# A change to a kernel

A Trainium2 kernel in raw Bass. Each change is traced through the code before it is run; then its result is given, and at the end why.

## The inputs

From the reference program:

~~~python
D_MODEL = 1024
BATCH = 1
SEQ = 256
DEPTH = 2
DEC_BATCH = 8
DEC_SEQ = 1
PAST_LEN = 256
PAGE_SIZE = 128
N_HEADS = 4
HEAD_DIM = 64
V_DIM = 2 * HEAD_DIM
QK_W = N_HEADS * 2 * HEAD_DIM
ATTN_W = N_HEADS * V_DIM
POOL_WINDOWS = (2, 4, 8, 16)
N_POOL_GROUPS = len(POOL_WINDOWS)
POOL_W = D_MODEL // 2
POOL_GROUP_W = POOL_W // N_POOL_GROUPS
POOL_BUF = max(POOL_WINDOWS) - 1
N_BRANCH = 2
IN_COLS = 2 * QK_W + ATTN_W + POOL_W + N_BRANCH * D_MODEL
N_BUCKETS = 32
MAX_DISTANCE = 128
D_FF = 2816
N_EXPERTS = 8
TOP_K = 2
D_EXPERT = 3584
N_DENSE = (DEPTH + 1) // 2
N_MOE = DEPTH // 2
Q_BLOCK = 128
EPS = 1e-6
kernel_name = "hybrid_diffattn_pool_gated_decoder_step"
F32 = jnp.float32
_drawn_inputs = setup_inputs
def setup_inputs(seed: int = 0) -> dict:
    key = jax.random.key(seed)
    ks = iter(jax.random.split(key, 40))
    def nrm(shape, scale):
        return jax.random.normal(next(ks), shape, F32) * scale
    n_pages = PAST_LEN // PAGE_SIZE
    n_used = DEC_BATCH * n_pages
    n_phys = n_used + max(1, n_used // 4)
    perm = jax.random.permutation(next(ks), n_phys)
    page_table = perm[:n_used].reshape(DEC_BATCH, n_pages).astype(jnp.int32)
    D = D_MODEL
    return {
        "x_prompt": nrm((BATCH, SEQ, D), 1.0),
        "x_sample": nrm((DEC_BATCH, DEC_SEQ, D), 1.0),
        "c_prompt": nrm((BATCH, D), 1.0),
        "c_sample": nrm((DEC_BATCH, D), 1.0),
        "cache_k": nrm((DEPTH, n_phys, PAGE_SIZE, N_HEADS, 2, HEAD_DIM), 1.0),
        "cache_v": nrm((DEPTH, n_phys, PAGE_SIZE, N_HEADS, V_DIM), 1.0),
        "state_pool": nrm((DEPTH, DEC_BATCH, POOL_BUF, POOL_W), 1.0),
        "page_table": page_table,
        "rel_bias": nrm((N_BUCKETS, N_HEADS), 0.5),
        "w_ada": nrm((DEPTH, D, 6 * D), 0.5 * D ** -0.5),
        "b_ada": nrm((DEPTH, 6 * D), 0.02),
        "g_mix": 1.0 + nrm((DEPTH, D), 0.02),
        "g_ffn": 1.0 + nrm((DEPTH, D), 0.02),
        "w_in": nrm((DEPTH, D, IN_COLS), D ** -0.5),
        "q_norm": 1.0 + nrm((DEPTH, 2, HEAD_DIM), 0.02),
        "k_norm": 1.0 + nrm((DEPTH, 2, HEAD_DIM), 0.02),
        "diff_lambda": nrm((DEPTH, 4, HEAD_DIM), 0.1),
        "subln": 1.0 + nrm((DEPTH, V_DIM), 0.02),
        "w_pool": nrm((DEPTH, N_POOL_GROUPS, POOL_GROUP_W, POOL_GROUP_W), POOL_GROUP_W ** -0.5),
        "pool_scale": 1.0 + nrm((DEPTH, POOL_W), 0.1),
        "w_branch": nrm((DEPTH, ATTN_W + POOL_W, D), (ATTN_W) ** -0.5),
        "w_out": nrm((DEPTH, D, D), D ** -0.5),
        "w_ff_gate": nrm((N_DENSE, D, D_FF), D ** -0.5),
        "w_ff_up": nrm((N_DENSE, D, D_FF), D ** -0.5),
        "w_ff_down": nrm((N_DENSE, D_FF, D), D_FF ** -0.5),
        "w_router": nrm((N_MOE, D, N_EXPERTS), D ** -0.5),
        "w_exp_gate": nrm((N_MOE, N_EXPERTS, D, D_EXPERT), D ** -0.5),
        "w_exp_up": nrm((N_MOE, N_EXPERTS, D, D_EXPERT), D ** -0.5),
        "w_exp_down": nrm((N_MOE, N_EXPERTS, D_EXPERT, D), D_EXPERT ** -0.5),
    }
def setup_inputs(seed=0):
    import zlib
    import numpy as np
    out = dict(_drawn_inputs(seed))
    spreads = {}
    factors = {'g_mix': 2.958,
     'g_ffn': 4.344,
     'q_norm': 7.171,
     'k_norm': 3.015,
     'diff_lambda': 2.977,
     'subln': 6.955}
    for name, (base, spread) in spreads.items():
        noise = np.random.default_rng([zlib.crc32(name.encode()), seed]).standard_normal(out[name].shape)
        drawn = base * np.exp(spread * noise) if base else spread * noise
        out[name] = __import__('jax').numpy.asarray(drawn.astype(out[name].dtype))
    for name, factor in factors.items():
        out[name] = (out[name] * factor).astype(out[name].dtype)
    return out
~~~

## The kernel

This version passes the check below. Parts that the changes do not touch are left out, as marked.

~~~python
from collections import namedtuple
from contextlib import ExitStack
import numpy as np
import concourse.bass as bass
from concourse import mybir
F32 = mybir.dt.float32
I32 = mybir.dt.int32
ALU = mybir.AluOpType
ACT = mybir.ActivationFunctionType
AX = mybir.AxisListType
P = 128
LAYERS = 2
D = 1024
DC = D // P
S = 256
NS = 8
T = S + NS
NC = 1 + NS
# ... lines 19 to 33 left out
E = 8
CAP = 96
BODY = 7
BODIES = FE // P // BODY
WIDE = BODY * P
SLICE = WIDE // 4
TILES = CAP // 32
TURNS = E * BODIES
# ... lines 42 to 61 left out
    half = BUCKETS // 2
# ... lines 63 to 65 left out
def constants():
    c = np.zeros((P, CW), np.float32)
    def put(name, a):
# ... lines 69 to 88 left out
    put("slot", np.tile(np.arange(CAP), (P, 1)))
    put("slot_col", np.arange(P).reshape(P, 1) % 32 + 32 * np.arange(TILES).reshape(1, TILES))
    put("first", np.tile(np.arange(8, 0, -1), (P, 1)))
# ... lines 92 to 94 left out
    put("fold", np.tile(np.eye(32)[:, 0:E], (4, 1)))
# ... lines 96 to 99 left out
    put("inv", np.tile(i.reshape(1, 64), (P, 1)))
# ... lines 101 to 103 left out
        self.engine, self.sem, self.n = engine, sem, 0
# ... lines 105 to 108 left out
def build(nc, A, O, const_in):
    ctx = ExitStack()
    with ctx:
# ... lines 112 to 115 left out
        bank = [ctx.enter_context(nc.psum_tensor(f"bank{i}", [P, 512], F32)) for i in range(8)]
# ... lines 117 to 121 left out
        mod = sb("mod", [P, 48, NC])
# ... lines 123 to 135 left out
        zeros = sb("zeros", [P, 256])
# ... lines 137 to 144 left out
        def layout(parts, at=0):
# ... lines 146 to 157 left out
        def const(name, rows=P):
            return cst[0:rows, CO[name][0]:CO[name][1]]
        ident, ones, halves, before = const("ident"), const("ones"), const("halves"), const("before")
        inv_count = const("inv").rearrange("p (g t) -> p g t", g=H)
        PRO = layout([("x_tok", [P, 2, D]), ("xs_tok", [NS, D]), ("c_tok", [NC, D]), ("c_act", [NC, D]),
# ... lines 163 to 165 left out
        ATT = layout([("q_raw", [P, H, T]), ("qz", [P, 2, H, S]), ("q_s", [P, H, NS]), ("kT", [P, H, T]),
                      ("vT", [P, H, T]), ("u_ext", [P, H, BUF + S]), ("u_s", [P, H, NS]), ("u_last", [P, H, 23]),
                      ("yT", [P, H, T]), ("gate", [P, GC, T]), ("v_tok", [P, 2, 512]), ("k_tok", [P, 2, 512]),
# ... lines 169 to 173 left out
        oT = ATT["q_raw"]
        q_wide = [ATT["gate"].rearrange("p a b -> p (a b)")[:, 8 * T:8 * T + 2048].rearrange("p (b n) -> p b n", b=4),
                  sq[:, :, :].rearrange("p a b -> p (a b)")[:, 0:2048].rearrange("p (b n) -> p b n", b=4)]
        o_sq = ATT["prob"].rearrange("p a b -> p (a b)")[:, 0:2 * T].rearrange("p (a b) -> p a b", a=2)
        scr_a = sq[:, :, :].rearrange("p a b -> p (a b)")[:, 0:4 * 271].rearrange("p (g t) -> p g t", g=4)
# ... lines 179 to 189 stand in the diff
        x_tok_s = flat["silu"][0:NS, 0:D]
        gate_tok = flat["act"][:, 0:D]
        gate_tok_s = flat["h_tok"][0:NS, 2 * D:3 * D]
        picked = [[v[:, i * D:(i + 1) * D] for i in range(2)] + [flat["h_tok"][0:NS, j * D:(j + 1) * D]]
                  for j, v in enumerate((hT_flat, sq_flat))]
# ... lines 195 to 200 stand in the diff
        def slot(s):
            if s < RING:
                return ring[:, s, :, :]
            return extra[:, s - RING, :].rearrange("p (c n) -> p c n", c=DC)
        def wide(s):
# ... lines 206 to 212 left out
        def pair_cols(s):
            return ring[:, s:s + 2, :, :].rearrange("p s c n -> p (s c n)").rearrange("p (c n) -> p c n", c=DC)
        def pair(s):
            return ring[:, s:s + 2, :, :].rearrange("p s c n -> p s (c n)")
        h_rows = nc.dram_tensor("h_rows", [E * T, D], F32, kind="Internal").ap()
# ... lines 218 to 224 stand in the diff
                 exp_out a_ready a_mm aT_out av_mm o_out raw_s_mm raw_s_out top_s_ready exp_s_out prob_s_ready a_s_mm
                 a_s_out o_s_out o_square o_sum_mm o_root o_ready d_ready pool_mm y_ready branch_out x_new silu_out
                 act_out y_mm y_added route_mm logits_out sel_ready rank_mm routed h_got_mm h_got_out put_y_mm
                 final_mm final_out stored dve_step kv_used v_turned eps_set h_scaled pb_mm pb_out w_pool_in pooled
                 exp_two v_out_u got_ready gu_used d_used gu_mm silu_e act_e turned y_out put_ready routing_mm
                 wide_out turn_mm turn_out all_up_mm all_act_raw all_y_mm all_added all_cmb_mm all_cmb h_put
                 h_in_ready y_stored y_kept y_got scaled gate_mm gate_tok_out out_stored""".split()
# ... lines 232 to 304 left out
        def experts(dve, step, f, act_t, silu, add_f, read_mod):
# ... lines 306 to 309 left out
            dve.tensor_copy(F["wt_wide"], bank[6][:, 0:T]).then_inc(s.logits_kept, 1)
# ... lines 311 to 328 left out
            dve.tensor_tensor(F["sel"][:, 0:3, :], F["sel"][:, 0:3, :], valid.to_broadcast([P, 3, E]), ALU.mult).then_inc(s.sel_ready, 1)
# ... lines 330 to 369 left out
            dve.tensor_tensor(F["wt"], F["wt"], key, ALU.add).then_inc(s.wt_ready, 1)
            base = Step(dve, s.scaled)
# ... lines 372 to 378 left out
                    dve.scalar_tensor_tensor(out=F["put"][:, t, :], in0=bank[5][:, 0:T],
                                             scalar=const("slot_col")[:, t:t + 1], in1=F["wt_wide"],
                                             op0=ALU.is_equal, op1=ALU.mult).then_inc(s.put_ready, 1)
            def add_picked(i):
                rows = min(P, T - i * P)
                x = x_tok[:, i, :] if i < 2 else x_tok_s
                gate = gate_tok if i < 2 else gate_tok_s
                for j in range(2):
                    base(dve.scalar_tensor_tensor(out=picked[j][i], in0=picked[j][i], scalar=m[0:rows, i, j:j + 1], in1=gate,
                                                  op0=ALU.mult, op1=ALU.mult))
                    base(dve.tensor_tensor(x, x, picked[j][i], ALU.add))
            most = dve.value_load(most_i[0:1, 0:1], min_val=0, max_val=T)
            with dve.If(most < CAP + 1):
                for m_ in range(TURNS):
                    e, b = m_ // BODIES, m_ % BODIES
                    for t in range(TILES):
                        dve.wait_ge(s.silu_e, TILES * m_ + t + 1)
                        if m_:
                            dve.wait_ge(s.turned, TILES * (m_ - 1) + t + 1)
                        dve.tensor_tensor(F["act_tok"][:, t, :].rearrange("p (i n) -> p n i", i=BODY),
                                          bank[t][:, SLICE:2 * SLICE].rearrange("p (n i) -> p n i", i=BODY),
                                          F["silu_tok"][:, t, :].rearrange("p (n i) -> p n i", i=BODY),
                                          ALU.mult).then_inc(s.act_e, 1)
                    if m_ >= 2:
                        dve.wait_ge(s.d_used, BODY * (m_ - 1))
                    for t in range(TILES):
                        dve.wait_ge(s.act_e, TILES * m_ + t + 1)
                        dve.transpose(F["actT"][:, m_ % 2, t, :], F["act_tok"][:, t, :]).then_inc(s.turned, 1)
# ... lines 407 to 409 left out
                            dve.tensor_copy(dst, src[0:E, 0:T]).then_inc(s.turn_out, 1)
                    if b == 2 and e < E - 1:
                        read_rows(e + 1)
                    if e == E - 1:
                        if b == 1:
# ... lines 415 to 436 stand in the diff
                step(dve.memset(f, 0.0))
                for dst, src in ((F["rankT"], bank[7]), (F["wtT"], bank[5])):
                    dve.wait_ge(s.turn_mm, 1)
                    dve.tensor_copy(dst, src[0:E, 0:T]).then_inc(s.turn_out, 1)
                for e in range(E):
# ... lines 442 to 444 left out
                with dve.Fori(0, E) as e:
                    with dve.Fori(0, BODIES) as b:
                        n = e * BODIES + b
                        for c in range(BODY):
                            dve.wait_ge(s.silu_e, n * BODY + (c + 1))
                            if c < BODY - 1:
                                dve.wait_ge(s.all_up_mm, n * (BODY - 1) + (c + 1))
# ... lines 452 to 454 left out
                            dve.wait_ge(s.all_act_raw, n * BODY + (c + 1))
                            dve.tensor_tensor(act_t[:, c, :], act_t[:, c, :], all_cmb[:, bass.ds(e, 1), :].rearrange("p e n -> p (e n)"),
                                              ALU.mult).then_inc(s.act_e, 1)
                        for j in range(DC):
                            if j < DC - 1:
                                dve.wait_ge(s.all_y_mm, n * (DC - 1) + (j + 1))
                            else:
                                dve.wait_ge(s.d_used, n * BODY + BODY)
# ... lines 463 to 467 left out
                for i in range(3):
                    rows = min(P, T - i * P)
                    for half in range(2):
# ... lines 471 to 474 left out
                        elif i == 1:
                            r.then_inc(s.final_out, 2)
                        else:
                            r.then_inc(s.final_out, 2)
        @block.sync
        def _(sp):
            cached = []
            for n, (key, src) in enumerate(stream):
                if key[0] in PAIRED:
                    if key[2] % 2 == 0:
                        if n >= RING:
                            sp.wait_ge(s.pages_used, freed(n + 1 - RING))
                        sp.dma_start(pair_cols(n % RING), src).then_inc(page_in[n % RING], 16)
                    continue
                if n >= RING:
                    sp.wait_ge(s.pages_used, freed(n - RING))
                if key[0] != "v":
                    sp.dma_start(slot(n % RING), src).then_inc(page_in[n % RING], 16)
                    continue
                if not cached:
                    sp.wait_ge(s.inputs_in, INPUTS)
                    cached = [sp.value_load(table[0:1, i:i + 1], min_val=0, max_val=PHYS - 1) for i in range(NS * PAGES)]
                for j in range(PAGES):
                    sp.dma_start(wide(n % RING)[:, 512 * j:512 * j + 512],
                                 A["cache_v"][key[1]][bass.ds(cached[PAGES * key[2] + j], 1)].rearrange(
                                     "o p h e -> (o p) (h e)")).then_inc(page_in[n % RING], 16)
            def gate_up_pages(m):
                e, b = m // BODIES, m % BODIES
                for r in range(DC):
                    for half, w in ((0, A["w_exp_gate"]), (1, A["w_exp_up"])):
                        at = eslot[2 * r + half]
                        if m:
                            sp.wait_ge(s.gu_used, DC * (m - 1) + r + 1)
                        else:
                            sp.wait_ge(s.pages_used, STRAIGHT - RING + 2 * r + 2)
                        sp.dma_start(wide(at)[:, 0:WIDE],
                                     w[0, e, r * P:(r + 1) * P, b * WIDE:(b + 1) * WIDE]).then_inc(page_in[at], 16)
            def down_pages(m):
                e, b = m // BODIES, m % BODIES
                rows = A["w_exp_down"][0, e, b * WIDE:(b + 1) * WIDE, :].rearrange("(p i) d -> p (i d)", i=BODY)
                for i in range(0, BODY, 2):
                    n = min(2, BODY - i)
                    at = eslot[2 * DC + i]
                    if m:
                        sp.wait_ge(s.d_used, BODY * (m - 1) + i + n)
                    elif at < RING:
                        sp.wait_ge(s.pages_used, STRAIGHT - RING + 2 * DC + i + n)
                    else:
                        sp.wait_ge(s.x_new, 3 * DC)
                        sp.wait_ge(s.pooled, LAYERS)
                    sp.dma_start(run(at, n), rows[:, i * D:(i + n) * D]).then_inc(page_in[at], 16)
            for m in range(TURNS):
                gate_up_pages(m)
# ... lines 528 to 537 stand in the diff
        @block.gpsimd
        def _(pool):
            rows = PRO["vec_a"], PRO["vec_b"]
            for dst, src in (
                    (rows[0][0:96, :], A["b_ada"].rearrange("l (j p) -> (l j) p", p=P)),
# ... lines 543 to 548 left out
                pool.dma_start(dst, src).then_inc(s.vectors_in, 16)
            for dst, src in (
# ... lines 551 to 554 left out
                pool.dma_start(dst, src).then_inc(s.inputs_in, 16)
            pool.wait_ge(s.eps_set, 3)
            pool.dma_start(w_route[:, :, 0:E], A["w_router"][0].rearrange("(c p) e -> p c e", p=P)).then_inc(s.inputs_in, 16)
            pool.wait_ge(s.inputs_in, INPUTS)
            page = [pool.value_load(table[0:1, i:i + 1], min_val=0, max_val=PHYS - 1) for i in range(NS * PAGES)]
            stores = 0
            for l in range(LAYERS):
                for b in range(NS):
                    pool.dma_start(O[7][l, b:b + 1, 0:BUF - 1, :], A["state_pool"][l, b:b + 1, 1:BUF, :]).then_inc(s.stored, 16)
# ... lines 564 to 570 left out
            for l in range(LAYERS):
# ... lines 572 to 583 left out
                for i in range(NS * PAGES):
                    if i == KV_RING:
                        pool.wait_ge(s.ks_ready, l + 1)
                        pool.dma_start(q_rows[NS * l:NS * l + NS, :], ATT["qs_tok"]).then_inc(s.q_kept, 16)
                        pool.wait_ge(s.q_kept, 16 * (l + 1))
                        pool.dma_start(q_wide[0], q_rows[NS * l:NS * l + 4, :].partition_broadcast(P)).then_inc(s.q_low_in, 16)
                        pool.wait_ge(s.d_ready, l + 1)
                        pool.dma_start(q_wide[1], q_rows[NS * l + 4:NS * l + NS, :].partition_broadcast(P)).then_inc(s.q_high_in, 16)
# ... lines 592 to 608 left out
                if l == 0:
                    pool.wait_ge(s.eps_set, 3)
                    for e in range(E):
                        for rows in h_rows[e * T:e * T + CAP, :], y_rows[e * CAP:(e + 1) * CAP, :]:
                            pool.dma_start(rows.rearrange("r (a n) -> r a n", a=4),
                                           zeros[0:CAP, :].unsqueeze(1).broadcast_to([CAP, 4, 256])).then_inc(s.stored, 16)
                            stores += 1
            pool.wait_ge(s.routed, 2)
            pool.wait_ge(s.tok_out, 12)
            for i in range(3):
                rows = min(P, T - i * P)
                for j in range(2):
                    pool.indirect_dma_start(h_rows, bass.IndirectOffsetOnAxis(ap=row_of[0:rows, j, i:i + 1], axis=0),
                                            FFN["h_tok"][0:rows, i, :], None).then_inc(s.h_put, 16)
# ... lines 623 to 631 left out
        def _(act):
            act.dma_start(PRO["c_tok"][0:1, :], A["c_prompt"]).then_inc(s.c_in, 16)
            act.dma_start(PRO["c_tok"][1:NC, :], A["c_sample"]).then_inc(s.c_in, 16)
            act.dma_start(cst[:, 0:2 * P], const_in[:, 0:2 * P]).then_inc(s.c_in, 16)
            act.dma_start(PRO["x_tok"], A["x_prompt"][0].rearrange("(i p) d -> p i d", p=P)).then_inc(s.tokens_in, 16)
            act.dma_start(PRO["xs_tok"], A["x_sample"].rearrange("b t d -> (b t) d")).then_inc(s.tokens_in, 16)
            act.dma_start(cst[:, 2 * P:WHOLE], const_in[:, 2 * P:WHOLE]).then_inc(s.rest_in, 16)
            act.dma_start(cst[0:NS, WHOLE:CW], const_in[0:NS, WHOLE:CW]).then_inc(s.rest_in, 16)
            act.wait_ge(s.c_in, 16 * 3)
# ... lines 641 to 645 left out
            def norm(n):
# ... lines 647 to 659 left out
                if n == 2 * LAYERS - 1:
                    act.wait_ge(s.pooled, LAYERS)
                    for i in range(3):
                        rows = min(P, T - i * P)
                        x = x_tok[:, i, :] if i < 2 else x_tok_s
                        for half in range(2):
                            act.wait_ge(s.tok_mm, 2 * i + half + 1)
                            act.copy(x[:, 512 * half:512 * half + 512], bank[2 * i + half][0:rows, :]).then_inc(s.tok_out, 1)
# ... lines 668 to 671 left out
            for l in range(LAYERS):
# ... lines 673 to 706 left out
                def read_k(i):
# ... lines 708 to 710 left out
                    act.copy(ATT["k_tok"][:, i, :], bank[7 - i][:, :]).then_inc(s.k_out, 1)
                def read_a(h):
# ... lines 713 to 715 left out
                    act.copy(ATT["aT"][:, h % 2, :], bank[h % 2][:, 0:384]).then_inc(s.aT_out, 1)
# ... lines 717 to 720 left out
                for g in range(GC):
# ... lines 722 to 727 left out
                    act.wait_ge(s.pages_used, used_up("z", l, 16 + g))
                    if g == 8:
                        act.wait_ge(s.raw_ready, NS * l + 4)
                    act.activation(ATT["gate"][:, g, :], bank[2 + g % 2][:, 0:T], ACT.Tanh, scale=0.5).then_inc(s.gate_out, 1)
# ... lines 732 to 759 left out
                if l == 0:
                    touch(ACT.Silu)
                    k = 0
                    for n in FF_GROUPS:
                        for c in range(n):
                            act.wait_ge(s.pages_used, used_up("gate", 0, k))
                            if c == 0:
                                act.wait_ge(s.act_out, k) if k else act.wait_ge(s.pooled, 1)
                            act.activation(FFN["silu"][:, c, :], bank[c % 2][:, 0:T], ACT.Silu).then_inc(s.silu_out, 1)
                            k += 1
                else:
                    touch(ACT.Exp)
                    for half in range(2):
                        act.wait_ge(s.tok_mm, 6 + half + 1)
                        for i in range(3):
                            rows = min(P, T - i * P)
                            act.copy(FFN["h_tok"][0:rows, i, :].rearrange("p (g r n) -> p r g n", g=4, r=DC)[:, 4 * half:4 * half + 4, :, :],
                                     bank[2 * i + half][0:rows, :].rearrange("p (r g n) -> p r g n", r=4, g=4)).then_inc(s.tok_out, 1)
                    act.wait_ge(s.logits_out, 1)
                    act.activation(FFN["max"][:, :, 3:4], FFN["max"][:, :, 3:4], ACT.Exp).then_inc(s.exp_two, 1)
                    touch(ACT.Silu)
                    act.wait_ge(s.routed, 1)
                    def read_y(e):
                        act.wait_ge(s.d_used, BODY * BODIES * (e + 1))
                        if e:
                            act.wait_ge(s.y_stored, 64 * e)
                        act.copy(FFN["y"][:, 0:2, :], bank[3][:, :].rearrange("p (t n) -> p t n", t=2)).then_inc(s.y_out, 1)
                        act.copy(FFN["y"][:, 2, :], bank[4][:, 0:S]).then_inc(s.y_out, 1)
                    def store_y(e):
                        act.wait_ge(s.y_out, 2 * (e + 1))
                        for q in range(4):
                            act.dma_start(y_rows[e * CAP:(e + 1) * CAP, q * S:(q + 1) * S].rearrange("(t r) n -> r t n", t=TILES),
                                          FFN["y"][32 * q:32 * q + 32, :, :]).then_inc(s.y_stored, 16)
                    def load_h(e):
                        if e == 1:
                            act.wait_ge(s.h_put, 16 * 6)
                        else:
                            act.wait_ge(s.h_got_out, TILES * e)
                        for g in range(4):
                            act.dma_start(h_in[32 * g:32 * g + 32, :, :],
                                          h_rows[e * T:e * T + CAP, g * S:(g + 1) * S].rearrange("(t r) n -> r t n", t=TILES)
                                          ).then_inc(s.h_in_ready, 16)
                    most = act.value_load(most_i[0:1, 0:1], min_val=0, max_val=T)
                    with act.If(most < CAP + 1):
                        for m in range(TURNS):
                            e, b = m // BODIES, m % BODIES
                            for t in range(TILES):
                                if t < TILES - 1:
                                    act.wait_ge(s.gu_mm, (TILES - 1) * m + t + 1)
                                else:
                                    act.wait_ge(s.gu_used, DC * (m + 1))
                                act.activation(FFN["silu_tok"][:, t, :], bank[t][:, 0:SLICE], ACT.Silu).then_inc(s.silu_e, 1)
                            if b == 0 and e:
                                read_y(e - 1)
                                store_y(e - 1)
                            if b == 1 and e < E - 1:
                                load_h(e + 1)
                            if m == 1:
# ... lines 818 to 826 stand in the diff
                                act.sem_inc(s.y_kept, 1)
                                act.wait_ge(s.routing_mm, 1)
                                act.copy(FFN["wt_wide"], bank[6][:, 0:T]).then_inc(s.wide_out, 1)
                        read_y(E - 1)
                    with act.Else():
                        with act.Fori(0, TURNS) as n:
                            for c in range(BODY):
                                act.wait_ge(s.gu_mm, n * BODY + (c + 1))
                                act.activation(FFN["silu"][:, c, :], bank[c % 2][:, 0:T], ACT.Silu).then_inc(s.silu_e, 1)
        @block.tensor
        def _(pe):
            used = [0]
# ... lines 839 to 847 left out
            def column(out, w, x, ready=None):
# ... lines 849 to 852 left out
                mm.then_inc(s.pages_used, 1)
            def modulation(l, n, b):
# ... lines 855 to 860 left out
                mm.then_inc(s.pages_used, 1)
            pe.wait_ge(s.c_in, 16 * 3)
# ... lines 863 to 869 left out
            pe.wait_ge(s.tokens_in, 16 * 2)
            for c in range(DC):
# ... lines 872 to 875 left out
                pe.transpose(bank[2 + c % 4][:, S:T], PRO["xs_tok"][:, c * P:(c + 1) * P], ident[0:NS, 0:NS]).then_inc(s.x_mm, 1)
            for n in range(4, 8):
                modulation(0, n, 0)
            pe.wait_ge(s.vectors_in, VECTORS)
            pe.transpose(bank[6][:, 0:112], PRO["vec_a"], ident[0:112, 0:112])
            pe.transpose(bank[6][:, 112:142], PRO["vec_b"], ident[0:30, 0:30]).then_inc(s.vec_mm, 1)
            def sums(n):
                if n % 2:
                    pe.wait_ge(s.sq_added, n // 2 + 1)
# ... lines 885 to 893 left out
            for n in range(8, 16):
                modulation(0, n, 0)
                if n in (13, 14):
                    if n == 13:
                        pe.wait_ge(s.inputs_in, INPUTS)
# ... lines 899 to 904 left out
            pe.wait_ge(s.rest_in, 16 * 2)
# ... lines 906 to 915 left out
            for l in range(LAYERS):
# ... lines 917 to 922 left out
                def z(i):
# ... lines 924 to 940 left out
                    mm.then_inc(s.pages_used, 1)
# ... lines 942 to 971 left out
                def values(b):
# ... lines 973 to 985 left out
                    mm.then_inc(s.pages_used, 1)
# ... lines 987 to 1080 left out
                for j in range(8):
# ... lines 1082 to 1086 left out
                    mm.then_inc(s.pages_used, 1)
                out_bank = (0, 1, 6)
                for j in range(8):
# ... lines 1090 to 1096 left out
                    mm.then_inc(s.pages_used, 1)
# ... lines 1098 to 1106 left out
                def full_down(n, k, adds):
                    downs = [page("down", l, k + c) for c in range(n)]
                    for j in range(DC):
                        if j >= 3 or adds:
                            pe.wait_ge(s.y_added, adds + max(j - 2, 0))
                        for c in range(n):
# ... lines 1113 to 1116 left out
                            if j == DC - 1:
                                mm.then_inc(s.pages_used, 1)
# ... lines 1119 to 1127 left out
            for i in range(3):
                rows = min(P, T - i * P)
                for half in range(2):
# ... lines 1131 to 1133 left out
                    t.then_inc(s.tok_mm, 1)
            def turn_h(c):
# ... lines 1136 to 1138 left out
                if c % 4 == 3:
                    tr.then_inc(s.tok_mm, 1)
# ... lines 1141 to 1147 left out
            pe.wait_ge(s.tok_out, 6)
# ... lines 1149 to 1155 left out
            pe.wait_ge(s.logits_kept, 1)
# ... lines 1157 to 1166 left out
            pe.matmul(bank[6][:, 320:320 + 4 * E], before, FFN["sel"][:, :, :].rearrange("p i e -> p (i e)"), start=True, stop=False,
                      skip_group_check=True)
            for j in range(3):
                mm = pe.matmul(bank[6][:, 320 + (j + 1) * E:320 + 4 * E].rearrange("p (i e) -> p i e", e=E), ones,
                               FFN["sel"][:, j, :].unsqueeze(1).broadcast_to([P, 3 - j, E]), start=False, stop=(j == 2),
# ... lines 1172 to 1175 left out
            def turn_routing():
                for src, dst in ((FFN["rank"], bank[7]), (FFN["wt"], bank[5])):
                    for i in range(3):
                        rows = min(P, T - i * P)
                        t = pe.transpose(dst[0:E, i * P:i * P + rows], src[0:rows, i, :], ident[0:rows, 0:rows])
# ... lines 1181 to 1183 left out
            def gather():
                pe.wait_ge(s.got_ready, 3)
                pe.wait_ge(s.tok_out, 12)
                for t in range(TILES):
                    for i in range(3):
                        rows = min(P, T - i * P)
                        for g in range(4):
                            mm = pe.matmul(bank[3 + t][32 * g:32 * g + 32, 0:S],
                                           FFN["got"][0:rows, i, 32 * t:32 * t + 32],
                                           FFN["h_tok"][0:rows, i, g * S:(g + 1) * S],
# ... lines 1194 to 1205 stand in the diff
                    if samples:
                        mm = pe.transpose(bank[5 + c // 4][0:NS, (c % 4) * P:(c % 4 + 1) * P], mod[:, 40 + c, 1:NC], ident)
                    else:
                        mm = pe.matmul(bank[5 + c // 4][:, (c % 4) * P:(c % 4 + 1) * P],
# ... lines 1210 to 1215 stand in the diff
                for r in range(DC):
                    at = eslot[2 * r]
                    pe.wait_ge(page_in[at], landed[at] + 16 * (m + 1))
                    pe.wait_ge(page_in[at + 1], landed[at + 1] + 16 * (m + 1))
                    w = pair(at)[:, :, 0:WIDE]
                    for t in range(TILES):
                        if r == 0 and m:
                            pe.wait_ge(s.act_e, TILES * (m - 1) + t + 1)
                        if r == 0 and m % BODIES == 0:
                            pe.wait_ge(s.h_got_out, TILES * e + t + 1)
                        for g in range(4):
                            mm = pe.matmul(bank[t][32 * g:32 * g + 32, 0:2 * SLICE].rearrange("p (s n) -> p s n", s=2),
                                           tokens[:, t, 32 * r:32 * r + 32], w[:, :, SLICE * g:SLICE * (g + 1)],
                                           start=(r == 0), stop=(r == DC - 1), skip_group_check=True)
                        if r == DC - 1 and t < TILES - 1:
                            mm.then_inc(s.gu_mm, 1)
                    mm.then_inc(s.gu_used, 1)
            def down_turn(m):
                e = m // BODIES
                if m % BODIES == 0:
                    if e:
                        pe.wait_ge(s.y_out, 2 * e)
                pe.wait_ge(s.turned, TILES * (m + 1))
                for i in range(BODY):
# ... lines 1240 to 1242 left out
                    for t in range(TILES):
                        for q in range(4):
                            mm = pe.matmul(bank[3 + t // 2][32 * q:32 * q + 32, (t % 2) * S:(t % 2 + 1) * S],
                                           FFN["actT"][:, m % 2, t, 32 * i:32 * i + 32], wide(at)[:, q * S:(q + 1) * S],
                                           start=(m % BODIES == 0 and i == 0 and t != 1), stop=(m % BODIES == BODIES - 1 and i == BODY - 1),
                                           skip_group_check=True)
# ... lines 1249 to 1263 stand in the diff
            pe.wait_ge(s.routed, 1)
            most = pe.value_load(most_i[0:1, 0:1], min_val=0, max_val=T)
            with pe.If(most < CAP + 1):
                for m in range(TURNS + 1):
                    if m < TURNS:
                        gate_up_turn(m)
                    if m == 0:
                        pe.wait_ge(s.wt_ready, 1)
# ... lines 1272 to 1279 left out
            with pe.Else():
                pe.wait_ge(s.h_got_out, TILES)
                pe.wait_ge(s.wt_ready, 1)
                turn_routing()
                pe.wait_ge(s.turn_out, 2)
                for e in range(E):
                    if e:
                        pe.wait_ge(s.all_cmb, e)
                    pe.matmul(bank[7][:, 0:T], chosen(e), FFN["wtT"], start=True, stop=True).then_inc(s.all_cmb_mm, 1)
                with pe.Fori(0, E) as e:
                    with pe.Fori(0, BODIES) as b:
                        n = e * BODIES + b
                        for c in range(BODY):
                            if c >= 2:
                                pe.wait_ge(s.act_e, n * BODY + (c - 1))
# ... lines 1295 to 1308 left out
                        pe.wait_ge(s.act_e, n * BODY + BODY)
                        for j in range(DC):
                            if j >= 4:
                                pe.wait_ge(s.all_added, n * DC + (j - 3))
                            for i in range(BODY):
# ... lines 1314 to 1318 left out
                                if j == DC - 1:
                                    mm.then_inc(s.d_used, 1)
# ... lines 1321 to 1332 left out
        def _(dve):
# ... lines 1334 to 1339 left out
            dve.memset(zeros[:, :], 0.0).then_inc(s.eps_set, 1)
# ... lines 1341 to 1356 left out
            dve.wait_ge(s.inputs_in, INPUTS)
            step(dve.tensor_copy(PRO["rb_rows"].rearrange("p (b h m) -> p b h m", b=NS, h=H),
                                 PRO["rb"].unsqueeze(1).unsqueeze(3).broadcast_to([BUCKETS + 1, NS, H, 2])))
            dve.tensor_copy(PRO["rb_wide"], PRO["rb"].unsqueeze(2).broadcast_to([BUCKETS + 1, H, P])).then_inc(s.wide_ready, 1)
# ... lines 1361 to 1393 left out
            def read_mod(l, b, first, last, spare, n=16):
                at = S * (first // 8 % 2) if n == 8 else 0
                dve.wait_ge(s.pages_used, used_up("ada", l, last))
# ... lines 1397 to 1407 left out
            for l in range(LAYERS):
# ... lines 1409 to 1425 left out
                def read_z(i):
                    dve.wait_ge(s.pages_used, used_up("z", l, i))
# ... lines 1428 to 1461 left out
                def past_scores(b):
                    dve.wait_ge(s.q_low_in if b < 4 else s.q_high_in, 16 * (l + 1))
# ... lines 1464 to 1542 left out
                def sample_weights():
# ... lines 1544 to 1546 left out
                    dve.tensor_copy(ATT["new_wide"], prob_s[:, PAST:PAST + 1].to_broadcast([64, P])).then_inc(s.prob_s_ready, 1)
# ... lines 1548 to 1596 left out
                for half in range(2):
                    dve.wait_ge(s.pages_used, used_up("v", l, 4 * half + 3))
# ... lines 1599 to 1618 left out
                for j in range(8):
                    dve.wait_ge(s.pb_mm, 8 * l + j + 1)
                    gate = ATT["gate"][:, 8 + j, :]
# ... lines 1622 to 1626 left out
                for j in range(8):
                    dve.wait_ge(s.pages_used, used_up("branch", l, j))
                    step(dve.scalar_tensor_tensor(out=hT[:, j, :], in0=ATT["gate"][:, j, :], scalar=1.0, in1=bank[4 + j % 2][:, 0:T],
                                                  op0=ALU.add, op1=ALU.mult))
                    dve.tensor_tensor(hT[:, j, :], hT[:, j, :], ATT["gate"][:, 8 + j, :], ALU.add).then_inc(s.branch_out, 1)
                dve.wait_ge(s.mod_out, 3 * l + 3)
                for j in range(8):
                    dve.wait_ge(s.pages_used, used_up("out", l, j))
# ... lines 1635 to 1695 left out
~~~

## The check

Each version is built for the chip and then run in the instruction-level simulator with its race detector on. The run must end, and the outputs must be finite and agree with the reference within bounds. A version can fail by a data race, a semaphore race, a deadlock, NaN or inf, wrong values, a read of memory that it has not written, or a refusal by the build. The simulator fills memory that was never written with NaN and refuses most reads of bytes that still belong to an earlier tile.

## Change 1, to the kernel above

~~~diff
--- before.py
+++ after.py
@@ -179,11 +179,13 @@
         scr_b = sq[:, :, :].rearrange("p a b -> p (a b)")[:, 4 * 271:7 * 271].rearrange("p (g t) -> p g t", g=3)
         FFN = layout([("extra", [P, EXTRA, D]), ("silu", [P, BODY, T]), ("act", [P, BODY, T]), ("fT", [P, DC, T]),
                       ("h_tok", [P, 3, D]), ("h_got", [P, TILES, DC * 32]), ("y", [P, TILES, S]), ("got", [P, 3, CAP]),
-                      ("put", [P, TILES, T]), ("silu_tok", [P, TILES, SLICE]), ("act_tok", [P, TILES, SLICE]),
+                      ("put", [P, TILES, T]), ("silu_act", [P, 2 * TILES * SLICE]),
                       ("actT", [P, 2, TILES, SLICE]), ("wt_wide", [P, T]), ("rankT", [E, T]), ("wtT", [E, T]),
                       ("logit", [P, 3, E]), ("rank", [P, 3, E]), ("sel", [P, 4, E]), ("wt", [P, 3, E]),
                       ("one", [P, 3, E]), ("two", [P, 3, E]), ("key", [P, 3, E]), ("max", [P, 3, 4]),
                       ("most", [P, 1]), ("tmp_s", [P, DC, NS])])
+        FFN["silu_tok"], FFN["act_tok"] = (
+            FFN["silu_act"][:, i * TILES * SLICE:(i + 1) * TILES * SLICE].rearrange("p (t n) -> p t n", t=TILES) for i in range(2))
         flat = {n: FFN[n].rearrange("p a b -> p (a b)") for n in ("fT", "silu", "act", "h_tok")}
         hT_flat, sq_flat, xT_flat = (v[:, :, :].rearrange("p a b -> p (a b)") for v in (hT, sq, xT))
         x_tok = flat["fT"][:, 0:2 * D].rearrange("p (i d) -> p i d", i=2)
@@ -195,6 +197,7 @@
         h_in = xT_flat[:, 0:TILES * S].rearrange("p (t n) -> p t n", t=TILES)
         h_got = [FFN["h_got"], xT_flat[:, TILES * S:2 * TILES * S].rearrange("p (t n) -> p t n", t=TILES)]
         all_cmb = FFN["h_tok"].rearrange("p a b -> p (a b)")[:, 0:E * T].rearrange("p (e n) -> p e n", e=E)
+        y_gated = FFN["silu_act"][:, 0:TILES * S].rearrange("p (t n) -> p t n", t=TILES)
         y_out = layout([("y_out", [P, 3, D])])["y_out"]
         most_i = sb("most_i", [P, 1], I32)
         extra = FFN["extra"]
@@ -218,7 +221,7 @@
         y_rows = nc.dram_tensor("y_rows", [E * CAP, D], F32, kind="Internal").ap()
         q_rows = nc.dram_tensor("q_rows", [LAYERS * NS, 512], F32, kind="Internal").ap()
         bias_dram = nc.dram_tensor("bias_rows", [P, H * WL], F32, kind="Internal").ap()
-        names = """logits_kept wt_ready sq_added q_kept q_low_in q_high_in inputs_in vectors_in tokens_in rest_in tok_mm tok_out c_in pages_used
+        names = """y_gated logits_kept wt_ready sq_added q_kept q_low_in q_high_in inputs_in vectors_in tokens_in rest_in tok_mm tok_out c_in pages_used
                  silu_c c_mm c_out x_mm x_out vec_mm vec_out wide_ready bias_mm bias_out bias_wrote lam_exp state_mm
                  state_out mod_out square_out sum_mm root_out h_ready z_out gate_out qk_square qk_sum_mm qk_root
                  qk_ready qs_mm ks_ready raw_ready v_mm v_out k_mm k_out vs_mm vs_out score_mm score_out top_ready
@@ -415,22 +418,27 @@
                             make_put()
                         if b == 2:
                             dve.wait_ge(s.y_got, 16 * 6)
-                            dve.wait_ge(s.gate_tok_out, 4)
+                            dve.wait_ge(s.gate_tok_out, 5)
                             add_picked(0)
                         if b == 3:
                             add_picked(1)
                             add_picked(2)
-                for q in range(4):
-                    n = slice(S * q, S * q + S)
-                    dve.wait_ge(s.put_y_mm, 2)
-                    base(dve.tensor_tensor(y_out[:, 0:2, n], bank[(0, 1, 2, 5)[q]][:, :].rearrange("p (i n) -> p i n", i=2),
-                                           gate_tok[:, n].unsqueeze(1).broadcast_to([P, 2, S]), ALU.mult))
-                    dve.tensor_tensor(y_out[:, 0:2, n], y_out[:, 0:2, n], x_tok[:, :, n], ALU.add).then_inc(s.final_out, 1)
-                for q in range(4):
-                    n = slice(S * q, S * q + S)
+                dve.wait_ge(s.d_used, BODY * TURNS)
+                gate = zeros[:, 0:S].unsqueeze(1)
+                dve.tensor_tensor(y_gated[:, 0:2, :], bank[3][:, :].rearrange("p (t n) -> p t n", t=2),
+                                  gate.broadcast_to([P, 2, S]), ALU.mult).then_inc(s.y_gated, 1)
+                dve.tensor_tensor(y_gated[:, 2, :], bank[4][:, 0:S], zeros[:, 0:S], ALU.mult).then_inc(s.y_gated, 1)
+                for i in range(2):
+                    dve.wait_ge(s.put_y_mm, i + 1)
+                    for half in range(2):
+                        n = slice(512 * half, 512 * half + 512)
+                        dve.tensor_tensor(y_out[:, i, n], bank[(0, 1, 2, 5)[2 * i + half]][:, :], x_tok[:, i, n],
+                                          ALU.add).then_inc(s.final_out, 1)
+                for half in range(2):
+                    n = slice(512 * half, 512 * half + 512)
                     dve.wait_ge(s.put_y_mm, 3)
-                    base(dve.tensor_tensor(y_out[0:NS, 2, n], bank[(6, 7, 3, 4)[q]][0:NS, 0:S], gate_tok_s[:, n], ALU.mult))
-                    dve.tensor_tensor(y_out[0:NS, 2, n], y_out[0:NS, 2, n], x_tok_s[:, n], ALU.add).then_inc(s.final_out, 1)
+                    base(dve.tensor_tensor(y_out[0:NS, 2, n], bank[6 + half][0:NS, :], gate_tok_s[:, n], ALU.mult))
+                    dve.tensor_tensor(y_out[0:NS, 2, n], y_out[0:NS, 2, n], x_tok_s[:, n], ALU.add).then_inc(s.final_out, 2)
             with dve.Else():
                 dve.wait_ge(s.tok_out, 6)
                 dve.wait_ge(s.h_put, 16 * 6)
@@ -528,10 +536,9 @@
                 if m:
                     down_pages(m - 1)
             down_pages(TURNS - 1)
-            for half in range(2):
-                n = slice(512 * half, 512 * half + 512)
-                sp.wait_ge(s.final_out, 2 * half + 2)
-                sp.dma_start(O[0][0].rearrange("(i p) d -> p i d", p=P)[:, :, n], y_out[:, 0:2, n]).then_inc(s.out_stored, 16)
+            for i in range(2):
+                sp.wait_ge(s.final_out, 2 * i + 2)
+                sp.dma_start(O[0][0, i * P:(i + 1) * P, :], y_out[:, i, :]).then_inc(s.out_stored, 16)
             sp.wait_ge(s.final_out, 8)
             sp.dma_start(O[1].rearrange("b t d -> (b t) d"), y_out[0:NS, 2, :]).then_inc(s.out_stored, 16)
             sp.wait_ge(s.out_stored, 16 * 3)
@@ -818,9 +825,11 @@
                                 for half in range(2):
                                     act.wait_ge(s.gate_mm, half + 1)
                                     act.copy(gate_tok[:, 512 * half:512 * half + 512], bank[5 + half][:, :]).then_inc(s.gate_tok_out, 1)
+                                act.wait_ge(s.gate_mm, 3)
+                                act.copy(zeros[:, 0:S], bank[7][:, 0:S]).then_inc(s.gate_tok_out, 1)
                             if m == 2:
                                 for half in range(2):
-                                    act.wait_ge(s.gate_mm, 2 + half + 1)
+                                    act.wait_ge(s.gate_mm, 3 + half + 1)
                                     act.copy(gate_tok_s[:, 512 * half:512 * half + 512], bank[5 + half][0:NS, :]).then_inc(s.gate_tok_out, 1)
                             if b == 1 and e == E - 1:
                                 act.wait_ge(s.y_stored, 64 * (E - 1))
@@ -1194,12 +1203,12 @@
                                            start=(i == 0), stop=(i == 2), skip_group_check=True)
                     mm.then_inc(s.h_got_mm, 1)
             def spread_routing(e):
-                pe.wait_ge(s.gate_tok_out, 4)
+                pe.wait_ge(s.gate_tok_out, 5)
                 pe.matmul(bank[5][:, 0:T], chosen(e), FFN["rankT"], start=True, stop=True)
                 pe.matmul(bank[6][:, 0:T], chosen(e), FFN["wtT"], start=True, stop=True).then_inc(s.routing_mm, 1)
             def spread_gate(samples):
                 if samples:
-                    pe.wait_ge(s.gate_tok_out, 2)
+                    pe.wait_ge(s.gate_tok_out, 3)
                 else:
                     pe.wait_ge(s.turn_out, 2)
                 for c in range(DC):
@@ -1210,6 +1219,12 @@
                                        mod[:, 40 + c, 0:1].to_broadcast([P, P]), ident, start=True, stop=True)
                     if c % 4 == 3:
                         mm.then_inc(s.gate_mm, 1)
+                if not samples:
+                    for c in range(DC):
+                        q = c // 2
+                        mm = pe.matmul(bank[7][32 * q:32 * q + 32, (c % 2) * P:(c % 2 + 1) * P],
+                                       mod[:, 40 + c, 0:1].to_broadcast([P, 32]), ident, start=True, stop=True)
+                    mm.then_inc(s.gate_mm, 1)
             def gate_up_turn(m):
                 e = m // BODIES
                 tokens = h_got[e % 2]
@@ -1249,15 +1264,19 @@
                     mm.then_inc(s.d_used, 1)
             def scatter():
                 pe.wait_ge(s.put_ready, TILES)
-                pe.wait_ge(s.y_out, 2 * E)
                 pe.wait_ge(s.act_e, TILES * TURNS)
                 for i in range(3):
                     rows = min(P, T - i * P)
+                    y = y_gated if i < 2 else FFN["y"]
                     for t in range(TILES):
+                        if i == 0:
+                            pe.wait_ge(s.y_gated, t // 2 + 1)
+                        if i == 2 and t == 0:
+                            pe.wait_ge(s.y_out, 2 * E)
                         for q in range(4):
-                            b, at = ((0, 1, 2, 5)[q], S * i) if i < 2 else ((6, 7, 3, 4)[q], 0)
-                            mm = pe.matmul(bank[b][0:rows, at:at + S], FFN["put"][32 * q:32 * q + 32, t, i * P:i * P + rows],
-                                           FFN["y"][32 * q:32 * q + 32, t, :], start=(t == 0), stop=(t == TILES - 1),
+                            mm = pe.matmul(bank[((0, 1), (2, 5), (6, 7))[i][q // 2]][0:rows, S * (q % 2):S * (q % 2) + S],
+                                           FFN["put"][32 * q:32 * q + 32, t, i * P:i * P + rows],
+                                           y[32 * q:32 * q + 32, t, :], start=(t == 0 and q % 2 == 0), stop=(t == TILES - 1),
                                            skip_group_check=True)
                     mm.then_inc(s.put_y_mm, 1)
             gather()
~~~

### Trace

1. Hunks in order.
- H1: `silu_tok` and `act_tok` become two views of one `silu_act` [P, 2·3·224 = 1344].
- H2: `y_gated` = `silu_act[:, 0:768]` as [P, 3, 256].
- H3: new semaphore `y_gated`.
- H4 (DVE): `gate_tok_out` wait 4→5; `y_gated` is written from banks 3 and 4 times `zeros`; the final adds go per token block i from banks (0,1),(2,5),(6,7); `final_out` increments 1,1,1,1,2,2.
- H5 (SP): prompt output stored per block i.
- H6 (ACT): copy `bank[7][:, 0:S]` into `zeros`; `gate_mm` waits shifted by one.
- H7 (PE): `gate_tok_out` waits 4→5 and 2→3.
- H8 (PE): eight matmuls into bank 7 by quadrant, one more `gate_mm`.
- H9 (PE `scatter`): `y_out` wait moved to i == 2; `y_gated` waits; new bank map; `start=(t == 0 and q % 2 == 0)`.

2. Layout. 1344 elements equal the two old 672-element entries, so the total is unchanged. `y_gated` covers all of `silu_tok` (0..671) and `act_tok` columns 672..767, the head of t = 0.

3. Counts. TURNS = 8·4 = 32 (BODIES = 28 // 7). `gate_mm`: prompt call 1, 2, then 3 for bank 7; sample call 4, 5. ACT waits 1, 2, 3, then 4, 5. `gate_tok_out`: 1, 2, 3 at m == 1, then 4, 5 at m == 2; PE waits 3 before the sample call, PE and DVE wait 5 later. `final_out` totals 4 + 4 = 8; SP waits 2, 4, 8. `y_gated` reaches 2, and `t // 2 + 1` gives 1, 1, 2. Each semaphore has one producer in the If arm, and all counts are reachable.

4. Else arm and H5. There `i == 1` and the last case increment by 2; the i == 0 lines are left out. The arm does not run when `most < CAP + 1`, and 264·2/8 = 66 tokens per expert on average against 96 makes the If arm the likely one.

5. Bank 7 in H8. Is `rankT` read out first? `pe.wait_ge(s.turn_out, 2)` stands at the head of the non-sample call, after the copies from banks 7 and 5. c = 0, 1 write quadrant 0, columns 0:128 and 128:256, each `start=True`; the second clears bits only, the data stays. Partition 32q+r, column n holds gate[256q + n], matching the quadrant layout of y. The operands start at partition 0, so these are column tiles of one row tile. ACT reads after `gate_mm` 3.

6. Overwrite of `zeros`. Its readers are the Pool DMAs at `l == 0`, `zeros[0:CAP, :]...then_inc(s.stored, 16)`. The ACT copy waits only on `gate_mm` 3. Is DMA completion ordered before it? The printed lines show no wait on `stored`. In the passing code the indirect scatter into `h_rows` writes rows those DMAs zero, so some wait is likely in the Pool lines 572–583 and 592–608, which are left out. If Pool waits before the scatter, `act.wait_ge(s.h_put, 16 * 6)` in `load_h(1)`, at m = 1 just before the copy, carries the order to ACT. This point stays open as a possible race.

7. The `y_gated` write. `dve.wait_ge(s.d_used, BODY * TURNS)` = 224 means the last down matmul finished. It followed `pe.wait_ge(s.turned, TILES * (m + 1))` = 96, so the last transpose has read `act_tok`, and the multiplies before it have read `silu_tok`. `zeros` is ready by the `gate_tok_out` 5 wait at b == 2. One PSUM input per instruction, all start partition 0: legal.

8. Neighbours on banks 3 and 4. ACT's closing `read_y(E - 1)` is kept: `act.wait_ge(s.d_used, BODY * BODIES * (e + 1))` = 7·4·8 = 224, then `act.copy(FFN["y"][:, 0:2, :], bank[3][:, :]...)` and the copy from `bank[4][:, 0:S]`. DVE waits for the same 224 and reads the whole of bank 3, then `bank[4][:, 0:S]`. Does anything order the two engines? DVE has no wait on `y_out` 16; ACT has no wait on `y_gated`. The Trainium skill, page "PSUM — Partial Sum Buffer", states that two different engines on one bank and quadrant at once raise the collision error, a ScalarE read with a VectorE read included, and that colliding readers mostly get wrong data. Both reads span all four quadrants and are released by the same increment. This is an unordered PSUM bank conflict on every run of the If arm.

9. `scatter` bank map. For i = 0, t = 0: q = 0 writes bank 0 columns 0:256, q = 1 bank 0 columns 256:512, q = 2 and 3 bank 1. Operands `put[32q:32q+32]` and `y[32q:32q+32]` start at partition 32q, so each q is a different row tile. The old map `(0, 1, 2, 5)[q]` gave every row tile its own bank. Now q = 0 and q = 1 issue back to back into bank 0, partitions 0..127, with no wait. The same skill page states that different row tiles may not access one bank at the same time, that software must synchronise them, and that this raised error 1004 at four or more fp32 columns; here there are 256. The pattern repeats for banks 1, 2, 5, 6, 7. A second bank conflict, or a refusal if the builder checks it; the builder's behaviour is not printed.

10. Accumulate flags. q = 0, t = 0 has start and clears the bits of bank 0 on the written quadrants; q = 1 without start finds its columns clear and overwrites; t = 1, 2 accumulate. For i = 2, rows = 8: quadrant 0 of banks 6, 7 cleared the same way. The arithmetic would be right in order: column S·(q%2) of bank q//2 is D column 256q. The gate is applied before the scatter for prompt tokens and after it for samples.

11. Removed wait `y_out` 2E at the head. It protected the read of `FFN["y"]` (kept at i == 2) and banks 3, 4, which the scatter no longer writes. Banks 0–2 are freed by `act_e` 96, which follows `silu_e`. Bank 5 is freed by `put_ready`. Bank 6: ACT's `wt_wide` copy precedes `put_ready`, as `put` reads `wt_wide`. Bank 7: ACT's `zeros` copy is covered by PE's `gate_tok_out` waits.

12. Final reads. DVE reads banks 0, 1 after `put_y_mm` 1 while PE writes 2, 5: different banks. Banks 2, 5 after 2 while PE writes 6, 7. `x_tok` was last written through `base(...)` steps. `y_out` at offset 0 aliases `extra`, whose pages are consumed by `d_used` 224, before the scatter finishes.

13. Ranking. No deadlock and no illegal operand appears in the printed lines. The `zeros` overwrite is only possible. The concurrent ACT and DVE reads of banks 3 and 4 at `d_used` 224 come first among the certain faults, and the same-bank writes from two row tiles follow directly in `scatter`. Both are PSUM bank conflicts, so the forecast is a data race.

Verdict before the run: it fails with a data race (chance of passing: 12 in 100).

### Result

The version failed with a data race.

~~~text
PsumBankConflict: PSUM bank conflict (core 0): Activation READ(bank3) and the earlier DVE READ(bank3) both use PSUM bank 3, partitions 0-31, and nothing orders them: the earlier instruction is DVE instruction #955 and engine Activation is only synchronized with DVE instructions through #946.
Prior Instruction I-15384 : DVE TensorTensor wait:S[d_used]>=224 out=[dt.float32@area_set+16616:[[21600, 128], [1, 512]]] in=[dt.float32@bank3_set:[[512, 128], [1, 512]], dt.float32@zeros_set:[[256, 128], [0, 2], [1, 256]]] op=AluOpType.mult  update:S[y_gated]++1
Current Instruction I-3380 : ACT TensorCopy wait:S[y_stored]>=448 out=[dt.float32@area_set+14768:[[21600, 128], [1, 512]]] in=[dt.float32@bank3_set:[[512, 128], [1, 512]]]  update:S[y_out]++1
~~~

## Trying a fix

Step 8: `y_gated` at `d_used` 224 (DVE #955) and `read_y(E - 1)` after `y_stored` 448 read bank 3; Activation knows DVE only through #946. ACT must wait for `y_gated` 2, since scatter needs that first. Step 9's row tiles sharing banks need PE waits between even and odd `q`.

~~~diff
--- before.py
+++ after.py
@@ -430,5 +430,5 @@
                 dve.tensor_tensor(y_gated[:, 2, :], bank[4][:, 0:S], zeros[:, 0:S], ALU.mult).then_inc(s.y_gated, 1)
                 for i in range(2):
-                    dve.wait_ge(s.put_y_mm, i + 1)
+                    dve.wait_ge(s.put_y_mm, 2 * i + 2)
                     for half in range(2):
                         n = slice(512 * half, 512 * half + 512)
@@ -437,5 +437,5 @@
                 for half in range(2):
                     n = slice(512 * half, 512 * half + 512)
-                    dve.wait_ge(s.put_y_mm, 3)
+                    dve.wait_ge(s.put_y_mm, 6)
                     base(dve.tensor_tensor(y_out[0:NS, 2, n], bank[6 + half][0:NS, :], gate_tok_s[:, n], ALU.mult))
                     dve.tensor_tensor(y_out[0:NS, 2, n], y_out[0:NS, 2, n], x_tok_s[:, n], ALU.add).then_inc(s.final_out, 2)
@@ -837,4 +837,5 @@
                                 act.wait_ge(s.routing_mm, 1)
                                 act.copy(FFN["wt_wide"], bank[6][:, 0:T]).then_inc(s.wide_out, 1)
+                        act.wait_ge(s.y_gated, 2)
                         read_y(E - 1)
                     with act.Else():
@@ -1269,15 +1270,18 @@
                     rows = min(P, T - i * P)
                     y = y_gated if i < 2 else FFN["y"]
-                    for t in range(TILES):
-                        if i == 0:
-                            pe.wait_ge(s.y_gated, t // 2 + 1)
-                        if i == 2 and t == 0:
-                            pe.wait_ge(s.y_out, 2 * E)
-                        for q in range(4):
-                            mm = pe.matmul(bank[((0, 1), (2, 5), (6, 7))[i][q // 2]][0:rows, S * (q % 2):S * (q % 2) + S],
-                                           FFN["put"][32 * q:32 * q + 32, t, i * P:i * P + rows],
-                                           y[32 * q:32 * q + 32, t, :], start=(t == 0 and q % 2 == 0), stop=(t == TILES - 1),
-                                           skip_group_check=True)
-                    mm.then_inc(s.put_y_mm, 1)
+                    for k in range(2):
+                        if k:
+                            pe.wait_ge(s.put_y_mm, 2 * i + 1)
+                        for t in range(TILES):
+                            if i == 0:
+                                pe.wait_ge(s.y_gated, t // 2 + 1)
+                            if i == 2 and t == 0:
+                                pe.wait_ge(s.y_out, 2 * E)
+                            for q in (k, k + 2):
+                                mm = pe.matmul(bank[((0, 1), (2, 5), (6, 7))[i][q // 2]][0:rows, S * k:S * k + S],
+                                               FFN["put"][32 * q:32 * q + 32, t, i * P:i * P + rows],
+                                               y[32 * q:32 * q + 32, t, :], start=(t == 0 and k == 0), stop=(t == TILES - 1),
+                                               skip_group_check=True)
+                        mm.then_inc(s.put_y_mm, 1)
             gather()
             pe.wait_ge(s.routed, 1)
~~~

ACT now reads banks 3 and 4 after both DVE reads, and DVE needs nothing from that ACT read, so no cycle arises. In `scatter` a bank's second row tile starts only after the first completes. `put_y_mm` counts six; DVE waits 2, 4, 6 and PE 1, 3, 5, all reachable. Remaining risks are a left-out reader of `put_y_mm` and a fault hidden after the old stop; both look less likely than a pass. Chance of passing: 79 in 100.

The patched version passed the check.

The run confirms that the patch cures the bank 3 race; it was not run on a chip. The row-tile waits were not tested alone. "ACT must wait for `y_gated` 2" overstates: 1 before bank 3's copy and 2 before bank 4's would do, so the patch also holds bank 3's copy behind a bank 4 read that it need not wait for. "DVE needs nothing from that ACT read" holds for `y_gated` and for `put_y_mm` 2 and 4, but `put_y_mm` 6 lies behind PE's `y_out` wait. There is still no cycle, because DVE raises `y_gated` to 2 before it waits for `put_y_mm`.

## Why change 1 failed

The deciding rule is in the message and in the Trainium skill, page "PSUM — Partial Sum Buffer": two engines may not use one bank and quadrant at once, reads included. A chip would meet the collision whenever the reads overlap. Before the change ACT alone read bank 3 at that point; DVE's later read sat behind `put_y_mm` 3, after PE's `y_out` wait.

The trace in hindsight. Step 8 decided it, with the right pair, bank and count. Step 12's "`y_out` at offset 0" rests on the printed default in `layout(parts, at=0)`; the body of `layout` is left out, so that value and the aliasing with `extra` are inferred, and nothing in the runs contradicts them. Steps 4 and 6 rested on left-out lines and said so. The `zeros` doubt of step 6 is settled for the checker: the patched version keeps that copy and passes. The If arm ran, as step 4 expected; the Else arm did not, so its `final_out` counts against H5's per-block stores stay untested. Step 9's row-tile conflict was not reported before the first run ended; the build accepted it. The patched version orders those row tiles, so whether the simulator would report the conflict is not shown.

To carry over. When a change makes another engine read or write a PSUM bank, check that waits order it against every other engine's access to that bank and quadrant; both waiting on the same producer count orders neither against the other, and read against read collides too.
